# A change to a kernel

A Trainium2 kernel in raw Bass. Each change is traced through the code before it is run; then its result is given, and at the end why.

## The inputs

From the reference program:

~~~python
D_MODEL = 1024
BATCH = 1
SEQ = 512
DEPTH = 1
DEC_BATCH = 1
DEC_SEQ = 1024
PAST_LEN = 128
GRID_W = 64
N_Q_HEADS = 16
N_KV_HEADS = 4
HEAD_DIM = 64
Q_BLOCK = 128
ROPE_THETA = 10000.0
AXIS_DIM = HEAD_DIM // 2
Q_WIDTH = N_Q_HEADS * HEAD_DIM
KV_WIDTH = N_KV_HEADS * HEAD_DIM
SSM_WIDTH = 512
SSM_GROUP = 16
N_SSM_GROUPS = SSM_WIDTH // SSM_GROUP
SSM_STATE = 64
N_DIRECTIONS = 2
STEP_MIN = 1e-3
STEP_MAX = 1e-1
D_FF = 4 * D_MODEL
EPS = 1e-6
IN_WIDTH = Q_WIDTH + 2 * KV_WIDTH + SSM_WIDTH + 2 * D_MODEL
SPLIT_POINTS = (
    Q_WIDTH,
    Q_WIDTH + KV_WIDTH,
    Q_WIDTH + 2 * KV_WIDTH,
    Q_WIDTH + 2 * KV_WIDTH + SSM_WIDTH,
    Q_WIDTH + 2 * KV_WIDTH + SSM_WIDTH + D_MODEL,
)
kernel_name = "hybrid_gated_s5_axial_gqa_encoder"
_drawn_inputs = setup_inputs
def setup_inputs(seed: int = 0) -> dict:
    key = jax.random.key(seed)
    ks = jax.random.split(key, 24)
    f32 = jnp.float32
    def normal(k, shape, scale):
        return jax.random.normal(k, shape, f32) * scale
    n_idx = jnp.arange(SSM_STATE, dtype=f32)
    lam_shape = (DEPTH, N_DIRECTIONS, N_SSM_GROUPS, SSM_STATE)
    return {
        "x_prompt": jax.random.normal(ks[0], (BATCH, SEQ, D_MODEL), f32),
        "x_sample": jax.random.normal(ks[1], (DEC_BATCH, DEC_SEQ, D_MODEL), f32),
        "norm_mix": 1.0 + normal(ks[2], (DEPTH, D_MODEL), 0.02),
        "w_in": normal(ks[3], (DEPTH, D_MODEL, IN_WIDTH), D_MODEL ** -0.5),
        "q_norm": 1.0 + normal(ks[4], (DEPTH, HEAD_DIM), 0.02),
        "k_norm": 1.0 + normal(ks[5], (DEPTH, HEAD_DIM), 0.02),
        "w_attn_proj": normal(ks[6], (DEPTH, Q_WIDTH, D_MODEL), Q_WIDTH ** -0.5),
        "ssm_lambda_re": -0.5 + normal(ks[7], lam_shape, 0.01),
        "ssm_lambda_im": math.pi * n_idx + normal(ks[8], lam_shape, 0.01),
        "ssm_log_step": jax.random.uniform(ks[9], (DEPTH, N_DIRECTIONS, N_SSM_GROUPS), f32,
                                           math.log(STEP_MIN), math.log(STEP_MAX)),
        "ssm_b_re": normal(ks[10], (DEPTH, N_DIRECTIONS, N_SSM_GROUPS, SSM_STATE, SSM_GROUP), SSM_GROUP ** -0.5),
        "ssm_b_im": normal(ks[11], (DEPTH, N_DIRECTIONS, N_SSM_GROUPS, SSM_STATE, SSM_GROUP), SSM_GROUP ** -0.5),
        "ssm_c_re": normal(ks[12], (DEPTH, N_DIRECTIONS, N_SSM_GROUPS, SSM_GROUP, SSM_STATE), SSM_STATE ** -0.5),
        "ssm_c_im": normal(ks[13], (DEPTH, N_DIRECTIONS, N_SSM_GROUPS, SSM_GROUP, SSM_STATE), SSM_STATE ** -0.5),
        "ssm_d": normal(ks[14], (DEPTH, SSM_WIDTH), 1.0),
        "w_glu_a": normal(ks[15], (DEPTH, SSM_WIDTH, D_MODEL), SSM_WIDTH ** -0.5),
        "w_glu_b": normal(ks[16], (DEPTH, SSM_WIDTH, D_MODEL), SSM_WIDTH ** -0.5),
        "w_out": normal(ks[17], (DEPTH, D_MODEL, D_MODEL), D_MODEL ** -0.5),
        "norm_mlp": 1.0 + normal(ks[18], (DEPTH, D_MODEL), 0.02),
        "w_ff1": normal(ks[19], (DEPTH, D_MODEL, D_FF), D_MODEL ** -0.5),
        "w_ff2": normal(ks[20], (DEPTH, D_FF, D_MODEL), D_FF ** -0.5),
    }
def setup_inputs(seed=0):
    import zlib
    import numpy as np
    out = dict(_drawn_inputs(seed))
    spreads = {}
    factors = {'norm_mix': 8.0, 'q_norm': 8.0, 'k_norm': 8.0, 'ssm_lambda_re': 8.0, 'norm_mlp': 3.251}
    for name, (base, spread) in spreads.items():
        noise = np.random.default_rng([zlib.crc32(name.encode()), seed]).standard_normal(out[name].shape)
        drawn = base * np.exp(spread * noise) if base else spread * noise
        out[name] = __import__('jax').numpy.asarray(drawn.astype(out[name].dtype))
    for name, factor in factors.items():
        out[name] = (out[name] * factor).astype(out[name].dtype)
    return out
~~~

## The kernel

This version passes the check below. Parts that the changes do not touch are left out, as marked.

~~~python
import math
from contextlib import ExitStack
import numpy as np
import concourse.bass as bass
from concourse import mybir
ALU = mybir.AluOpType
ACT = mybir.ActivationFunctionType
AX = mybir.AxisListType
F32 = mybir.dt.float32
F32R = mybir.dt.float32r
P = 128
D_MODEL = 1024
D_FF = 4096
HEAD = 64
NQ, NKV = 16, 4
LEN_A, LEN_B = 512, 1024
TOK = LEN_A + LEN_B
BLK = 512
NBLK = TOK // BLK
KD = D_MODEL // P
EPS = 1e-6
GRID_W = 64
ROPE_THETA = 10000.0
CHUNK = 8
GROUPS, GC, STATE = 32, 16, 64
LN_EXP = "natural_log_exp_and_others"
Q_T, K_T, V_T, U_T, GA_T, GS_T = 0, 8, 10, 12, 16, 24
PROJ_T = 32
def f32(ap):
    return ap.bitcast(F32)
def alone(eng, turn):
    eng.sem_inc(turn, 1)
def three_products(pe, out, whi, wlo, xhi, xlo, start, stop):
# ... lines 34 to 46 stand in the diff
        eps = sb("p1_eps", [P, 1])
        ones = sb("p1_ones", [P, P])
        w_raw = [sb(f"p1_wraw{s}", [P, KD, P]) for s in range(2)]
# ... lines 50 to 59 stand in the diff
        sq_used = sem("p1_sq_used")
        ln_done = sem("p1_ln_done")
        rs_ready = sem("p1_rs_ready")
        xhi_ready = sem("p1_xhi_ready")
        xlo_ready = sem("p1_xlo_ready")
        whi_ready = sem("p1_whi_ready")
        wlo_ready = sem("p1_wlo_ready")
# ... lines 67 to 317 stand in the diff
    with ExitStack() as ctx:
        sb = lambda name, shape, dt=F32: ctx.enter_context(nc.sbuf_tensor(name, shape, dt))
        sem = lambda name: ctx.enter_context(nc.semaphore(name))
        G = GROUPS
        lam = sb("s_lam", [P, 2, G])
        lstep = sb("s_lstep", [P, G])
        bb_in = sb("s_b", [P, 2, G, GC])
        cc = sb("s_c", [P, 2, G, GC])
        dd = sb("s_d", [GC, G])
        sign = sb("s_sign", [P, 1])
        ident = sb("s_ident", [P, P])
        half_pi = sb("s_half_pi", [P, 1])
        z = sb("s_z", [P, 2, G])
        tmp = sb("s_tmp", [P, 4, G])
        ang = sb("s_ang", [P, 2, G])
        mag = sb("s_mag", [P, G])
        ratio = sb("s_ratio", [P, G])
# ... lines 335 to 362 left out
        ps = ctx.enter_context(nc.psum_tensor("s_ps", [P, 8, BLK], F32))
        S_BANK, Y_BANK, W_BANK = 0, 4, 6
# ... lines 365 to 388 left out
        with nc.Block() as block:
            @block.sync
            def _(sp):
                for dst, src in ((lam, lam_d), (lstep, step_d), (bb_in, b_d), (cc, c_d), (dd, d_d),
                                 (sign, sign_d), (ident, ident_d)):
                    sp.dma_start(dst[:], src).then_inc(par_in, 16)
# ... lines 395 to 418 left out
            def _(act):
                act.wait_ge(par_in, 16 * 7)
                act.activation(lstep[:], lstep[:], ACT.Exp).then_inc(a_done, 1)
                act.wait_ge(angle_ready, 1)
                act.activation(mag[:], z[:, 0], ACT.Exp).then_inc(polar_ready, 1)
                act.activation(ratio[:], z[:, 0], ACT.Exp, scale=float(CHUNK)).then_inc(polar_ready, 1)
                act.activation(unit[:, 0, 1], ang[:, 0], ACT.Sin).then_inc(polar_ready, 1)
                act.activation(unit[:, 0, 0], ang[:, 1], ACT.Sin, scale=-1.0,
                               bias=half_pi[:, 0:1]).then_inc(polar_ready, 1)
                for h in range(2):
                    if h:
                        act.wait_ge(s_done, NB)
                    for i in range(2 * HALF // 4):
                        act.wait_ge(t_done, h * (2 * HALF // 4) + i + 1)
                        j, g0 = divmod(4 * i, HALF)
                        act.activation(in_w[:, j, g0:g0 + 4],
                                       ps[:, W_BANK + i % 2].rearrange("p (g c) -> p g c", g=4),
                                       ACT.Copy).then_inc(t_read, 1)
                    if h:
                        act.wait_ge(y_out[0], 16 * 2 * CHUNK)
                    for b in range(NB):
                        act.wait_ge(y_done, h * NB + b + 1)
                        act.activation(y[:, b * BATCH:(b + 1) * BATCH].rearrange("p (b g) k -> p b g k", b=2),
                                       ps[:, Y_BANK:Y_BANK + 2, 0:2 * NCH].rearrange("p b (g k) -> p b g k", g=2),
                                       ACT.Gelu_apprx_tanh).then_inc(y_ready, 1)
            @block.gpsimd
            def _(pool):
# ... lines 446 to 475 left out
            def _(dve):
# ... lines 477 to 491 left out
                pair = lambda t: (t[:, 0], t[:, 1])
# ... lines 493 to 555 left out
                for h in range(2):
# ... lines 557 to 575 left out
                    for i in range(HALF // 4):
                        g4 = slice(4 * i, 4 * i + 4)
                        view = lambda b: ps[0:GC, b].rearrange("p (g l c) -> p g l c", g=4, l=8)
# ... lines 579 to 589 left out
                    for b in range(NB):
# ... lines 591 to 615 left out
                        hr, hi = hs[b % 2]
# ... lines 617 to 628 left out
            def _(pe):
# ... lines 630 to 689 left out
        sb = lambda name, shape, dt=F32: ctx.enter_context(nc.sbuf_tensor(name, shape, dt))
        sem = lambda name: ctx.enter_context(nc.semaphore(name))
# ... lines 692 to 706 left out
        ps = ctx.enter_context(nc.psum_tensor("a_ps", [P, 8, BLK], F32))
# ... lines 708 to 713 left out
        stored = [sem(f"a_stored{s}") for s in range(2)]
# ... lines 715 to 724 left out
        ln_done = sem("a_ln_done")
# ... lines 726 to 790 left out
            def _(pool):
                pool.sem_inc(plo_done, QKP)
                with pool.Fori(0, STEPS // QKP) as i:
                    for s in range(QKP):
                        pool.wait_ge(phi_done, QKP * i + (s + 1))
                        pool.wait_ge(pv_done, QKP * i + (s + 1))
                        pool.tensor_tensor(p_lo[s][:], p32[s][:], f32(p_hi[s][:]),
                                           ALU.subtract).then_inc(plo_done, 1)
# ... lines 799 to 946 left out
def tail(nc, mix, proj, x_t, w_tail, gain, ones_d, y_t):
    with ExitStack() as ctx:
        sb = lambda name, shape, dt=F32: ctx.enter_context(nc.sbuf_tensor(name, shape, dt))
        sem = lambda name: ctx.enter_context(nc.semaphore(name))
# ... lines 951 to 957 left out
        w_raw = [sb(f"t_wraw{s}", [P, KD, P]) for s in range(2)]
        w_hi = [sb(f"t_whi{s}", [P, KD, P], F32R) for s in range(2)]
        w_lo = [sb(f"t_wlo{s}", [P, KD, P], F32R) for s in range(2)]
# ... lines 961 to 966 left out
        rs = sb("t_rs", [P, BLK])
        gn = sb("t_gain", [P, KD])
        eps = sb("t_eps", [P, 1])
        ones = sb("t_ones", [P, P])
        ps = ctx.enter_context(nc.psum_tensor("t_ps", [P, 8, BLK], F32))
        A_BANK, G_BANK, O_BANK, F1_BANK, F2_BANK, MEAN = 0, 2, 6, 0, 2, 4
        const_in = sem("t_const_in")
        eps_set = sem("t_eps_set")
        act_turn = sem("t_act_turn")
        w_in_s = [sem(f"t_w_in{s}") for s in range(2)]
# ... lines 977 to 982 left out
        whi_ready = sem("t_whi_ready")
        wlo_ready = sem("t_wlo_ready")
        summed = sem("t_summed")
# ... lines 986 to 994 left out
        sq_ready = sem("t_sq_ready")
        sq_used = sem("t_sq_used")
        ln_done = sem("t_ln_done")
        rs_ready = sem("t_rs_ready")
# ... lines 999 to 1009 left out
        with nc.Block() as block:
            @block.sync
            def _(sp):
# ... lines 1013 to 1061 left out
            def _(pool):
                pool.sem_inc(wlo_ready, 2)
                with pool.Fori(0, NBLK * TAIL_T // 2 + 1) as i:
                    for s in range(2):
                        pool.wait_ge(whi_ready, 2 * i + (s + 1))
                        pool.wait_ge(w_in_s[s], 16 * i + 16)
                        pool.tensor_tensor(w_lo[s][:], w_raw[s][:], f32(w_hi[s][:]),
                                           ALU.subtract).then_inc(wlo_ready, 1)
            @block.scalar
            def _(act):
# ... lines 1072 to 1083 left out
                with act.Fori(0, NBLK) as b:
                    act.preload_act_table(ACT.Sigmoid)
                    act.wait_ge(summed, b * TAIL_T + 2)
                    for c in range(6):
                        s = c % 2
                        act.wait_ge(mix_in[s], b * 48 + (c // 2 + 1) * 16)
                        dst = h_hi[:, 2 * c:2 * c + 2] if c < 4 else y_hi[:, 2 * c - 8:2 * c - 6]
# ... lines 1091 to 1106 left out
                    with act.Fori(0, KD // 2) as i:
                        for s in range(2):
# ... lines 1109 to 1112 left out
                            act.activation(h_hi[:, m], x1[:, m], ACT.Identity,
                                           scale=gn[:, bass.ds(m, 1)]).then_inc(hhi_ready, 1)
# ... lines 1115 to 1117 left out
                    for kind, q, j0 in SECT:
                        def pair(i, first=False):
                            for s in range(2):
                                j = 2 * i + (j0 + s)
                                f = 2 * i + (QUART * q + s)
                                if kind == "f1":
                                    act.wait_ge(summed, b * TAIL_T + j + 3)
                                    act.wait_ge(tsq_ready, b * (4 * QUART) + f + 1)
                                    act.activation(ta[s][:], ps[:, F1_BANK + s],
                                                   ACT.Relu).then_inc(relu_ready, 1)
                                w_high(b, j + 2, s)
                                if kind == "f1":
                                    if first and s == 0:
                                        act.wait_ge(sq_used, b * KD + KD + 2)
                                        act.activation(rs[:], ps[:, MEAN], ACT.Ln,
                                                       bias=eps[:, 0:1]).then_inc(ln_done, 1)
                                        act.wait_ge(ln_done, b + 1)
                                        act.activation(rs[:], rs[:], ACT.Exp,
                                                       scale=-0.5).then_inc(rs_ready, 1)
                                    act.wait_ge(t_ready, b * (4 * QUART) + f + 1)
                                    alone(act, act_turn)
                                    act.activation(a_hi[q % 2][:, 2 * i + s], tb[s][:],
                                                   ACT.Square).then_inc(ahi_ready, 1)
# ... lines 1141 to 1148 left out
            def _(dve):
# ... lines 1150 to 1153 left out
                for s_ in (merged32, mlo_ready, tsq_ready):
                    dve.sem_inc(s_, 1)
                dve.wait_ge(const_in, 32)
                with dve.Fori(0, NBLK) as b:
                    for c in range(6):
                        dst, hi = ((h_lo[:, 2 * c:2 * c + 2], h_hi[:, 2 * c:2 * c + 2]) if c < 4 else
                                   (y_lo[:, 2 * c - 8:2 * c - 6], y_hi[:, 2 * c - 8:2 * c - 6]))
                        dve.wait_ge(mixhi_ready, b * 6 + c + 1)
                        dve.tensor_tensor(dst, g_raw[c % 2][:], f32(hi), ALU.subtract).then_inc(mixlo_ready, 1)
                    with dve.Fori(0, KD // 2) as i:
                        for s in range(2):
                            mm = b * KD + 2 * i + s
                            dve.wait_ge(sg_ready, mm + 2)
                            dve.wait_ge(summed, b * TAIL_T + 4 * i + (2 * s + 3))
                            dve.wait_ge(mhi_ready, mm + 1)
                            dve.wait_ge(mlo_ready, mm + 1)
                            dve.tensor_tensor(ta[s][:], ps[:, A_BANK + s], sg[s][:, 0],
                                              ALU.mult).then_inc(merge_step, 1)
                            dve.wait_ge(sgb_ready, mm + 1)
                            dve.tensor_tensor(tb[s][:], ps[:, G_BANK + 2 * s], sgb[s][:],
                                              ALU.mult).then_inc(merge_step, 1)
                            dve.wait_ge(merge_step, mm * 3 + 8)
                            dve.tensor_tensor(tb[s][:], tb[s][:], sg[s][:, 1], ALU.mult).then_inc(merge_step, 1)
                            dve.wait_ge(merge_step, mm * 3 + 9)
                            dve.tensor_tensor(tc[s][:], ta[s][:], tb[s][:], ALU.add).then_inc(merged32, 1)
                            dve.wait_ge(mhi_ready, mm + 2)
                            dve.tensor_tensor(a_lo[0][:, 2 * i + s], tc[s][:], f32(a_hi[0][:, 2 * i + s]),
                                              ALU.subtract).then_inc(mlo_ready, 1)
                    with dve.Fori(0, KD // 2) as i:
                        for s in range(2):
                            m = 2 * i + s
                            dve.wait_ge(x1_in, b * 16 + 16)
                            dve.wait_ge(summed, b * TAIL_T + 2 * i + (S2 + s + 3))
                            dve.tensor_tensor(x1[:, m], ps[:, O_BANK + s], x1[:, m],
                                              ALU.add).then_inc(x1_ready, 1)
                            dve.wait_ge(hhi_ready, b * KD + m + 1)
                            dve.scalar_tensor_tensor(h_lo[:, m], x1[:, m], gn[:, bass.ds(m, 1)],
                                                     f32(h_hi[:, m]), ALU.mult,
                                                     ALU.subtract).then_inc(hlo_ready, 1)
                    for kind, q, j0 in SECT:
                        with dve.Fori(0, PAIRS) as i:
                            for s in range(2):
                                n = 2 * i + s
                                f = b * (4 * QUART) + 2 * i + (QUART * q + s)
                                if kind == "f1":
                                    if (q, s) == (0, 0):
                                        dve.wait_ge(rs_ready, b + 1)
                                    dve.wait_ge(relu_ready, f + 3)
                                    dve.wait_ge(ahi_ready, f + 1)
                                    dve.tensor_tensor(tb[s][:], ta[s][:], rs[:], ALU.mult).then_inc(t_ready, 1)
# ... lines 1204 to 1209 left out
                                    dve.tensor_tensor(a_lo[q % 2][:, n], tc[s][:], f32(a_hi[q % 2][:, n]),
                                                      ALU.subtract).then_inc(alo_ready, 1)
                                else:
                                    dve.wait_ge(summed, b * TAIL_T + 2 * i + (j0 + s + 3))
                                    if q:
                                        dve.wait_ge(f2_added, f - 5)
                                    dve.tensor_tensor(x1[:, n], ps[:, F2_BANK + s], x1[:, n],
                                                      ALU.add).then_inc(f2_added, 1)
            @block.tensor
            def _(pe):
                pe.sem_inc(summed, 2)
                pe.sem_inc(sq_used, 2)
                pe.wait_ge(const_in, 32)
                def weights(b, j):
                    pe.wait_ge(whi_ready, b * TAIL_T + j + 1)
                    pe.wait_ge(wlo_ready, b * TAIL_T + j + 3)
                def product(bank, s, x_hi, x_lo, k0=0, n=KD, each=None, done=True):
                    for k in range(n):
                        if each:
                            each(k)
                        mm = three_products(pe, ps[:, bank], w_hi[s][:, k0 + k], w_lo[s][:, k0 + k],
                                            x_hi[:, k], x_lo[:, k], k == 0, k == n - 1)
                    if done:
                        mm.then_inc(summed, 1)
                def add_square(b, k, s):
                    pe.wait_ge(sq_ready, b * KD + k + 1)
                    pe.matmul(ps[:, MEAN], ones[:], sgb[s][:], start=isinstance(k, int) and k == 0,
                              stop=isinstance(k, int) and k == KD - 1, skip_group_check=True).then_inc(sq_used, 1)
                with pe.Fori(0, NBLK) as b:
# ... lines 1239 to 1261 left out
                    for kind, q, j0 in SECT:
                        def pair(i, first=False):
                            for s in range(2):
                                n = b * (4 * QUART) + 2 * i + (QUART * q + s)
                                weights(b, 2 * i + (j0 + s))
                                if kind == "f1":
                                    pe.wait_ge(relu_ready, n + 1)
                                    product(F1_BANK + s, s, h_hi, h_lo, each=(
                                        lambda k: pe.wait_ge(hlo_ready, b * KD + k + 1))
                                        if first and s == 0 else None)
                                    if first and s == 0 and q == 0:
                                        add_square(b, KD - 2, 0)
                                        add_square(b, KD - 1, 1)
                                else:
                                    pe.wait_ge(f2_added, n + 1)
                                    product(F2_BANK + s, s, a_hi[q % 2], a_lo[q % 2], each=(
                                        lambda k: pe.wait_ge(alo_ready, b * (4 * QUART) + QUART * q + k + 3))
                                        if first and s == 0 else None)
                        pair(0, True)
                        with pe.Fori(1, PAIRS) as i:
                            pair(i)
def encoder_layer(nc, ap, y_t):
    scratch = lambda name, shape: nc.dram_tensor(name, shape, F32).ap()
# ... lines 1285 to 1292 stand in the diff
              mix[0:8].rearrange("t p n -> (t p) n").rearrange("(h d) n -> h d n", d=HEAD))
    tail(nc, mix, proj, ap["x_t"], ap["w_tail_t"], ap["norm_mlp_t"], ap["model_mean"], y_t)
def tiles(w):
    k, m = w.shape
    return w.reshape(k // P, P, m // P, P).transpose(2, 1, 0, 3)
def tail_stream(w_attn, w_glu_a, w_glu_b, w_out, w_ff1, w_ff2):
    attn, f1 = tiles(w_attn), tiles(w_ff1)
    glu = np.concatenate([tiles(w_glu_a), tiles(w_glu_b)], 2)
    f2 = tiles(w_ff2).reshape(KD, P, D_FF // P // QUART, QUART, P).transpose(2, 0, 1, 3, 4)
    parts = [np.stack([attn, glu], 1).reshape(2 * KD, P, KD, P), tiles(w_out)]
    parts += [f1[QUART * q:QUART * (q + 1)] if kind == "f1" else f2[q] for kind, q in MLP_ORDER]
    return np.ascontiguousarray(np.concatenate(parts + [attn[:1], glu[:1]], 0))
def token_order(length):
    return np.arange(length).reshape(length // CHUNK, CHUNK).T.reshape(-1)
def rope_tables():
    axis = HEAD // 2
    inv = (ROPE_THETA ** (-np.arange(0, axis, 2, dtype=np.float32) / np.float32(axis))).astype(np.float32)
    out = []
    for length in (LEN_A, LEN_B):
        t = token_order(length)
        ang = np.concatenate([(t // GRID_W)[None, :].astype(np.float32) * inv[:, None],
                              (t % GRID_W)[None, :].astype(np.float32) * inv[:, None]], 0)
        cos, sin = np.repeat(np.cos(ang), 2, 0), np.repeat(np.sin(ang), 2, 0)
        sin[0::2] *= -1
        out.append(np.tile(np.stack([cos, sin], 1), (2, 1, 1)))
    return np.ascontiguousarray(np.concatenate(out, 2).astype(np.float32))
def layouts(v):
    lay = np.ascontiguousarray
# ... lines 1321 to 1323 left out
    two = lambda a, b: np.stack([g(a), g(b)])
    return {
        "x_t": lay(x.reshape(NBLK, BLK, KD, P).transpose(0, 3, 2, 1)),
        "w_in_t": lay(tiles(g("w_in"))),
        "norm_mix_t": lay(g("norm_mix").reshape(KD, P).T),
        "norm_mlp_t": lay(g("norm_mlp").reshape(KD, P).T),
        "qk_gain": lay(np.tile(np.stack([g("q_norm"), g("k_norm")], 1), (2, 1))),
# ... lines 1331 to 1343 left out
def kernel(**inputs):
# ... lines 1345 to 1354 left out
    for start, length in ((0, LEN_A), (LEN_A, LEN_B)):
        part = y[start:start + length].reshape(CHUNK, length // CHUNK, D_MODEL).transpose(1, 0, 2)
        out.append(np.ascontiguousarray(part.reshape(1, length, D_MODEL)))
    return tuple(out)
~~~

## The check

Each version is built for the chip and then run in the instruction-level simulator with its race detector on. The run must end, and the outputs must be finite and agree with the reference within bounds. A version can fail by a data race, a semaphore race, a deadlock, NaN or inf, wrong values, a read of memory that it has not written, or a refusal by the build. The simulator fills memory that was never written with NaN and refuses most reads of bytes that still belong to an earlier tile.

## Change 1, to the kernel above

~~~diff
--- before.py
+++ after.py
@@ -34,13 +34,16 @@
     pe.matmul(out, whi, xhi, start=start, stop=False)
     pe.matmul(out, whi, xlo, start=False, stop=False)
     return pe.matmul(out, wlo, xhi, start=False, stop=stop)
-def project(nc, x_t, w_in, gain, ones_d, proj):
+SWAP = [i ^ 1 for i in range(32)]
+QK_T = V_T
+def project(nc, x_t, w_in, gain, ones_d, qk_gain, head_mean_d, tables_d, proj, roped):
     with ExitStack() as ctx:
         sb = lambda name, shape, dt=F32: ctx.enter_context(nc.sbuf_tensor(name, shape, dt))
         sem = lambda name: ctx.enter_context(nc.semaphore(name))
-        x = sb("p1_x", [P, NBLK, KD, BLK])
         x_hi = sb("p1_xhi", [P, NBLK, KD, BLK], F32R)
         x_lo = sb("p1_xlo", [P, NBLK, KD, BLK], F32R)
+        x_slot = [sb(f"p1_x{s}", [P, KD, BLK]) for s in range(2)]
+        x = [x_slot[b % 2] for b in range(NBLK)]
         sq = sb("p1_sq", [P, 2, BLK])
         rs = sb("p1_rs", [P, TOK])
         g = sb("p1_gain", [P, KD])
@@ -50,10 +53,17 @@
         w_hi = [sb(f"p1_whi{s}", [P, KD, P], F32R) for s in range(2)]
         w_lo = [sb(f"p1_wlo{s}", [P, KD, P], F32R) for s in range(2)]
         stage = [sb(f"p1_stage{s}", [P, TOK]) for s in range(2)]
+        table = x_slot[1][:].rearrange("p k n -> p (k n)")[:, 0:2 * TOK].rearrange("p (x n) -> p x n", x=2)
+        head_gain = sb("p1_head_gain", [P, 2])
+        hmean = sb("p1_hmean", [P, P])
+        head_rs, qn, sw = (sb(f"p1_{n}", [P, 2, BLK]) for n in ("head_rs", "qn", "sw"))
+        r_hi, r_lo = (sb(f"p1_{n}", [P, 2, BLK], F32R) for n in ("r_hi", "r_lo"))
         acc = ctx.enter_context(nc.psum_tensor("p1_acc", [P, 6, BLK], F32))
         mean = ctx.enter_context(nc.psum_tensor("p1_mean", [P, 2, BLK], F32))
+        MEAN_BANK = (0, 1, 1)
         const_in = sem("p1_const_in")
-        x_in = [sem(f"p1_x_in{b}") for b in range(NBLK)]
+        rope_in = sem("p1_rope_in")
+        x_in = [sem(f"p1_x_in{b}") for b in range(4 + NBLK)]
         w_in_s = [sem(f"p1_w_in{s}") for s in range(2)]
         eps_set = sem("p1_eps_set")
         sq_ready = sem("p1_sq_ready")
@@ -67,251 +77,244 @@
         summed = sem("p1_summed")
         evicted = sem("p1_evicted")
         stored = [sem(f"p1_stored{s}") for s in range(2)]
+        hsq_ready = sem("p1_hsq_ready")
+        hmean_ready = sem("p1_hmean_ready")
+        hln_done = sem("p1_hln_done")
+        hrs_ready = sem("p1_hrs_ready")
+        qn_ready = sem("p1_qn_ready")
+        sw_ready = sem("p1_sw_ready")
+        cos_ready = sem("p1_cos_ready")
+        sin_ready = sem("p1_sin_ready")
+        sum_ready = sem("p1_sum_ready")
+        hi_ready = sem("p1_hi_ready")
+        lo_ready = sem("p1_lo_ready")
+        roped_out = [sem(f"p1_roped_out{s}") for s in range(2)]
+        dve_turn = sem("p1_dve_turn")
+        QK_PAIRS = QK_T // 2
+        PAIRS_ = PROJ_T // 2
+        NQK = NBLK * QK_T
+        cols = lambda b: slice(b * BLK, (b + 1) * BLK)
+        def all_pairs(eng, pair):
+            pair(0, False, True)
+            with eng.Fori(1, QK_PAIRS) as i:
+                pair(i, True, True)
+            pair(QK_PAIRS, True, False)
+            with eng.Fori(QK_PAIRS + 1, PAIRS_ - 1) as i:
+                pair(i, False, False)
+            pair(PAIRS_ - 1, False, False)
+        def is_first(i):
+            return isinstance(i, int) and i == 0
+        def has(i, r, behind, own):
+            return own if r >= 0 else behind
         with nc.Block() as block:
             @block.sync
             def _(sp):
                 def load_w(m, s):
                     sp.dma_start(w_raw[s][:], w_in[m]).then_inc(w_in_s[s], 16)
-                for s in range(2):
-                    sp.sem_inc(stored[s], 16)
                 sp.dma_start(g[:], gain).then_inc(const_in, 16)
-                sp.dma_start(ones[:], ones_d).then_inc(const_in, 16)
-                sp.dma_start(x[:, 0], x_t[0]).then_inc(x_in[0], 16)
+                for j in range(4):
+                    sp.dma_start(x[0][:, 2 * j:2 * j + 2], x_t[0][:, 2 * j:2 * j + 2]).then_inc(x_in[j], 16)
+                    if j == 0:
+                        sp.dma_start(ones[:], ones_d).then_inc(const_in, 16)
                 load_w(0, 0)
                 load_w(1, 1)
-                for b in range(1, NBLK):
-                    sp.dma_start(x[:, b], x_t[b]).then_inc(x_in[b], 16)
-                def pair(i, more):
+                sp.dma_start(x[1][:], x_t[1]).then_inc(x_in[4], 16)
+                sp.dma_start(hmean[:], head_mean_d).then_inc(rope_in, 16)
+                sp.dma_start(head_gain[:], qk_gain).then_inc(rope_in, 16)
+                sp.wait_ge(xlo_ready, KD)
+                sp.dma_start(x[2][:], x_t[2]).then_inc(x_in[5], 16)
+                sp.wait_ge(xlo_ready, 2 * KD)
+                sp.dma_start(table, tables_d).then_inc(rope_in, 16)
+                def pair(i, behind, own):
                     for s in range(2):
-                        if more:
-                            sp.wait_ge(wlo_ready, 2 * i + s + 3)
+                        if not isinstance(i, int) or i < PAIRS_ - 1:
+                            sp.wait_ge(wlo_ready, 2 * i + (s + 1))
                             load_w(2 * i + s + 2, s)
-                        sp.wait_ge(evicted, 6 + 3 * (2 * i + s + 1))
-                        sp.dma_start(proj[2 * i + s], stage[s][:]).then_inc(stored[s], 16)
-                with sp.Fori(0, PROJ_T // 2 - 1) as i:
-                    pair(i, True)
-                pair(PROJ_T // 2 - 1, False)
+                        if behind:
+                            for b in range(NBLK):
+                                r = 3 * s + b - 6
+                                sp.wait_ge(lo_ready, 6 * i + (r + 1))
+                                for l, part in enumerate((r_hi, r_lo)):
+                                    dst = roped[l].rearrange("(t h) d n -> t (h d) n", h=2)
+                                    sp.dma_start(dst[2 * i - 2 + s][:, cols(b)],
+                                                 f32(part[:, r % 2])).then_inc(roped_out[r % 2], 16)
+                        if not own:
+                            sp.wait_ge(evicted, 6 * i + (6 + 3 * s + 3))
+                            sp.dma_start(proj[2 * i + s], stage[s][:]).then_inc(stored[s], 16)
+                all_pairs(sp, pair)
                 for s in range(2):
-                    sp.wait_ge(stored[s], 16 * (PROJ_T // 2) + 16)
+                    sp.wait_ge(roped_out[s], 16 * NQK)
+                    sp.wait_ge(stored[s], 16 * (PAIRS_ - QK_PAIRS))
             @block.scalar
             def _(act):
                 act.preload_act_table_set(LN_EXP)
                 act.wait_ge(const_in, 32)
                 act.wait_ge(eps_set, 1)
+                def high(s, count):
+                    act.wait_ge(w_in_s[s], count)
+                    act.activation(w_hi[s][:], w_raw[s][:], ACT.Copy).then_inc(whi_ready, 1)
                 for b in range(NBLK):
-                    act.wait_ge(x_in[b], 16)
                     for k in range(KD):
-                        act.activation(x_hi[:, b, k], x[:, b, k], ACT.Identity,
+                        if b:
+                            act.wait_ge(x_in[3 + b], 16)
+                        else:
+                            act.wait_ge(x_in[k // 2], 16)
+                        act.activation(x_hi[:, b, k], x[b][:, k], ACT.Identity,
                                        scale=g[:, k:k + 1]).then_inc(xhi_ready, 1)
                         act.wait_ge(sq_used, b * KD + k + 1)
-                        act.activation(sq[:, k % 2], x[:, b, k], ACT.Square).then_inc(sq_ready, 1)
+                        act.activation(sq[:, k % 2], x[b][:, k], ACT.Square).then_inc(sq_ready, 1)
                     if b < 2:
-                        act.wait_ge(w_in_s[b], 16)
-                        act.activation(w_hi[b][:], w_raw[b][:], ACT.Copy).then_inc(whi_ready, 1)
+                        high(b, 16)
                     act.wait_ge(sq_used, 2 + (b + 1) * KD)
-                    act.activation(rs[:, b * BLK:(b + 1) * BLK], mean[:, b % 2], ACT.Ln,
+                    act.activation(rs[:, cols(b)], mean[:, MEAN_BANK[b]], ACT.Ln,
                                    bias=eps[:, 0:1]).then_inc(ln_done, 1)
                     act.wait_ge(ln_done, b + 1)
-                    act.activation(rs[:, b * BLK:(b + 1) * BLK], rs[:, b * BLK:(b + 1) * BLK],
+                    act.activation(rs[:, cols(b)], rs[:, cols(b)],
                                    ACT.Exp, scale=-0.5).then_inc(rs_ready, 1)
-                with act.Fori(1, PROJ_T // 2) as i:
-                    for s in range(2):
-                        act.wait_ge(w_in_s[s], 16 * i + 16)
-                        act.wait_ge(summed, 6 + 3 * (2 * i + s - 1))
-                        act.activation(w_hi[s][:], w_raw[s][:], ACT.Copy).then_inc(whi_ready, 1)
+                def pair(i, behind, own):
+                    first, last = is_first(i), isinstance(i, int) and i == PAIRS_ - 1
+                    for r in range(6):
+                        if has(i, r, behind, own):
+                            act.wait_ge(evicted, 6 * i + (6 + r + 1))
+                            if not first or r >= 2:
+                                act.wait_ge(hmean_ready, 6 * i + (r - 1))
+                            act.activation(sq[:, r % 2], stage[r // 3][:, cols(r % 3)],
+                                           ACT.Square).then_inc(hsq_ready, 1)
+                        k = r - 1
+                        if has(i, k, behind, own):
+                            act.wait_ge(hmean_ready, 6 * i + (k + 1))
+                            if not first or k >= 2:
+                                act.wait_ge(qn_ready, 6 * i + (k - 1))
+                            act.activation(head_rs[:, k % 2], mean[:, k % 2], ACT.Ln,
+                                           bias=eps[:, 0:1]).then_inc(hln_done, 1)
+                            act.wait_ge(hln_done, 6 * i + (k + 1))
+                            act.activation(head_rs[:, k % 2], head_rs[:, k % 2], ACT.Exp,
+                                           scale=-0.5).then_inc(hrs_ready, 1)
+                        k = r - 2
+                        if has(i, k, behind, own):
+                            act.wait_ge(sum_ready, 6 * i + (k + 1))
+                            if not first or k >= 2:
+                                act.wait_ge(roped_out[k % 2], 96 * i + 32 * (k // 2))
+                            act.activation(r_hi[:, k % 2], qn[:, k % 2], ACT.Copy).then_inc(hi_ready, 1)
+                        if r % 3 == 2 and not last:
+                            s = r // 3
+                            act.wait_ge(summed, 6 * i + (3 * s + 3))
+                            high(s, 16 * i + 32)
+                all_pairs(act, pair)
+            @block.gpsimd
+            def _(pool):
+                pool.wait_ge(rope_in, 48)
+                with pool.Fori(0, QK_PAIRS) as i:
+                    for r in range(6):
+                        pool.wait_ge(sw_ready, 6 * i + (r + 1))
+                        pool.tensor_tensor(sw[:, r % 2], sw[:, r % 2], table[:, 1, cols(r % 3)],
+                                           ALU.mult).then_inc(sin_ready, 1)
             @block.vector
             def _(dve):
                 dve.memset(eps[:], EPS).then_inc(eps_set, 1)
-                dve.sem_inc(wlo_ready, 2)
                 dve.sem_inc(evicted, 6)
-                def low(m, s):
-                    dve.wait_ge(whi_ready, m + 1)
+                def low(s, count):
+                    dve.wait_ge(whi_ready, count)
                     dve.tensor_tensor(w_lo[s][:], w_raw[s][:], f32(w_hi[s][:]),
                                       ALU.subtract).then_inc(wlo_ready, 1)
-                def evict(m, i, s, b):
-                    dve.wait_ge(summed, 6 + 3 * m + b + 1)
-                    if b == 0:
-                        dve.wait_ge(stored[s], 16 * i + 16)
-                    dve.tensor_tensor(stage[s][:, b * BLK:(b + 1) * BLK], acc[:, 3 * s + b],
-                                      rs[:, b * BLK:(b + 1) * BLK], ALU.mult).then_inc(evicted, 1)
                 dve.wait_ge(const_in, 32)
                 for b in range(NBLK):
                     for k in range(KD):
                         dve.wait_ge(xhi_ready, b * KD + k + 1)
-                        dve.scalar_tensor_tensor(x_lo[:, b, k], x[:, b, k], g[:, k:k + 1],
+                        dve.wait_ge(sq_ready, b * KD + k + 1)
+                        dve.scalar_tensor_tensor(x_lo[:, b, k], x[b][:, k], g[:, k:k + 1],
                                                  f32(x_hi[:, b, k]), ALU.mult,
                                                  ALU.subtract).then_inc(xlo_ready, 1)
-                    if b == 0:
-                        low(0, 0)
-                dve.wait_ge(rs_ready, NBLK)
-                def pair(i, more):
-                    for s in range(2):
-                        m = 2 * i + s
-                        if s == 0 or more:
-                            if s == 1:
-                                dve.wait_ge(w_in_s[0], 16 * i + 32)
-                            else:
-                                dve.wait_ge(w_in_s[1], 16 * i + 16)
-                            dve.wait_ge(summed, 3 * m + 6)
-                            low(m + 1, 1 - s)
-                        for b in range(NBLK):
-                            evict(m, i, s, b)
-                with dve.Fori(0, PROJ_T // 2 - 1) as i:
-                    pair(i, True)
-                pair(PROJ_T // 2 - 1, False)
+                    if b < 2:
+                        low(b, b + 1)
+                dve.wait_ge(rope_in, 48)
+                def rope(i, r, kind):
+                    n, s, tok = 6 * i, r % 2, cols(r % 3)
+                    early = is_first(i) and r < 2
+                    dve.wait_ge(hrs_ready, n + (r + 1))
+                    if not early:
+                        dve.wait_ge(lo_ready, n + (r - 1))
+                    dve.scalar_tensor_tensor(qn[:, s], stage[r % 6 // 3][:, tok], head_gain[:, kind:kind + 1],
+                                             head_rs[:, s], ALU.mult, ALU.mult).then_inc(qn_ready, 1)
+                    dve.wait_ge(qn_ready, n + (r + 1))
+                    alone(dve, dve_turn)
+                    dve.stream_shuffle(sw[:, s], qn[:, s], SWAP).then_inc(sw_ready, 1)
+                    dve.wait_ge(sw_ready, n + (r + 1))
+                    dve.tensor_tensor(qn[:, s], qn[:, s], table[:, 0, tok], ALU.mult).then_inc(cos_ready, 1)
+                    dve.wait_ge(cos_ready, n + (r + 1))
+                    dve.wait_ge(sin_ready, n + (r + 1))
+                    dve.tensor_tensor(qn[:, s], qn[:, s], sw[:, s], ALU.add).then_inc(sum_ready, 1)
+                    dve.wait_ge(hi_ready, n + (r + 1))
+                    dve.tensor_tensor(r_lo[:, s], qn[:, s], f32(r_hi[:, s]), ALU.subtract).then_inc(lo_ready, 1)
+                def pair(i, behind, own, kinds=(0, 0)):
+                    first, last = is_first(i), isinstance(i, int) and i == PAIRS_ - 1
+                    for r in range(6):
+                        s, b = divmod(r, NBLK)
+                        dve.wait_ge(summed, 6 * i + (r + 1))
+                        if b == 0 and not own and not (isinstance(i, int) and i == QK_PAIRS):
+                            dve.wait_ge(stored[s], 16 * i - 16 * QK_PAIRS)
+                        if first:
+                            dve.wait_ge(rs_ready, min(r + 1, NBLK))
+                        dve.tensor_tensor(stage[s][:, cols(b)], acc[:, r], rs[:, cols(b)],
+                                          ALU.mult).then_inc(evicted, 1)
+                        if has(i, r - 2, behind, own):
+                            rope(i, r - 2, kinds[int(r >= 2)])
+                        if b == 2 and not last:
+                            low(s, 2 * i + (s + 3))
+                pair(0, False, True)
+                with dve.Fori(1, K_T // 2) as i:
+                    pair(i, True, True)
+                pair(K_T // 2, True, True, (0, 1))
+                pair(QK_PAIRS, True, False, (1, 1))
+                with dve.Fori(QK_PAIRS + 1, PAIRS_ - 1) as i:
+                    pair(i, False, False)
+                pair(PAIRS_ - 1, False, False)
             @block.tensor
             def _(pe):
                 pe.sem_inc(sq_used, 2)
-                pe.sem_inc(summed, 6)
                 pe.wait_ge(const_in, 32)
-                for b in range(NBLK):
-                    if b == 2:
-                        pe.wait_ge(ln_done, 1)
-                    for k in range(KD):
-                        pe.wait_ge(sq_ready, b * KD + k + 1)
-                        pe.matmul(mean[:, b % 2], ones[:], sq[:, k % 2], start=(k == 0),
-                                  stop=(k == KD - 1)).then_inc(sq_used, 1)
-                with pe.Fori(0, PROJ_T // 2) as i:
-                    for s in range(2):
-                        m = 2 * i + s
-                        pe.wait_ge(whi_ready, m + 1)
-                        pe.wait_ge(wlo_ready, m + 3)
-                        for b in range(NBLK):
+                def head_mean(i, k):
+                    pe.wait_ge(hsq_ready, 6 * i + (k + 1))
+                    if is_first(i) and k < 2:
+                        pe.wait_ge(rs_ready, (1, 3)[k])
+                    else:
+                        pe.wait_ge(hln_done, 6 * i + (k - 1))
+                    pe.matmul(mean[:, k % 2], hmean[:], sq[:, k % 2], start=True,
+                              stop=True).then_inc(hmean_ready, 1)
+                def pair(i, behind, own):
+                    first = is_first(i)
+                    for r in range(6):
+                        s, b = divmod(r, NBLK)
+                        if first and r < NBLK:
+                            if b == 2:
+                                pe.wait_ge(ln_done, 2)
+                            for k in range(KD):
+                                pe.wait_ge(sq_ready, b * KD + k + 1)
+                                pe.matmul(mean[:, MEAN_BANK[b]], ones[:], sq[:, k % 2], start=(k == 0),
+                                          stop=(k == KD - 1)).then_inc(sq_used, 1)
                             pe.wait_ge(xlo_ready, KD * (b + 1))
-                            pe.wait_ge(evicted, 3 * m + b + 1)
-                            for k in range(KD):
-                                mm = three_products(pe, acc[:, 3 * s + b], w_hi[s][:, k], w_lo[s][:, k],
-                                                    x_hi[:, b, k], x_lo[:, b, k], k == 0, k == KD - 1)
-                            mm.then_inc(summed, 1)
-SWAP = [i ^ 1 for i in range(32)]
-def rope_prep(nc, proj, gains_d, head_mean_d, tables_d, roped):
-    with ExitStack() as ctx:
-        sb = lambda name, shape, dt=F32: ctx.enter_context(nc.sbuf_tensor(name, shape, dt))
-        sem = lambda name: ctx.enter_context(nc.semaphore(name))
-        two = lambda name, dt=F32: [sb(f"r_{name}{s}", [P, TOK], dt) for s in range(2)]
-        raw, sq, rs, qn, sw = (two(n) for n in ("raw", "sq", "rs", "qn", "sw"))
-        hi, lo = two("hi", F32R), two("lo", F32R)
-        table = sb("r_table", [P, 2, TOK])
-        gains = sb("r_gains", [P, 2])
-        hmean = sb("r_hmean", [P, P])
-        eps = sb("r_eps", [P, 1])
-        ps = ctx.enter_context(nc.psum_tensor("r_ps", [P, 2, 4, BLK], F32))
-        NT = V_T
-        const_in = sem("r_const_in")
-        eps_set = sem("r_eps_set")
-        dve_turn = sem("r_dve_turn")
-        raw_in = [sem(f"r_raw_in{s}") for s in range(2)]
-        out_done = [sem(f"r_out_done{s}") for s in range(2)]
-        sq_ready = sem("r_sq_ready")
-        mean_ready = sem("r_mean_ready")
-        ln_done = sem("r_ln_done")
-        rs_ready = sem("r_rs_ready")
-        qn_ready = sem("r_qn_ready")
-        sw_ready = sem("r_sw_ready")
-        cos_ready = sem("r_cos_ready")
-        sin_ready = sem("r_sin_ready")
-        sum_ready = sem("r_sum_ready")
-        hi_ready = sem("r_hi_ready")
-        lo_ready = sem("r_lo_ready")
-        with nc.Block() as block:
-            @block.sync
-            def _(sp):
-                for s in range(2):
-                    sp.sem_inc(out_done[s], 16)
-                sp.dma_start(gains[:], gains_d).then_inc(const_in, 16)
-                sp.dma_start(hmean[:], head_mean_d).then_inc(const_in, 16)
-                sp.dma_start(table[:], tables_d).then_inc(const_in, 16)
-                for s in range(2):
-                    sp.dma_start(raw[s][:], proj[s]).then_inc(raw_in[s], 16)
-                def pair(i, more):
-                    for s in range(2):
-                        t = 2 * i + s
-                        if more:
-                            sp.wait_ge(qn_ready, t + 2)
-                            sp.dma_start(raw[s][:], proj[t + 2]).then_inc(raw_in[s], 16)
-                        sp.wait_ge(lo_ready, t + 2)
-                        for l, part in enumerate((hi, lo)):
-                            sp.dma_start(roped[l].rearrange("(t h) d n -> t (h d) n", h=2)[t],
-                                         f32(part[s][:])).then_inc(out_done[s], 16)
-                with sp.Fori(0, NT // 2 - 1) as i:
-                    pair(i, True)
-                pair(NT // 2 - 1, False)
-                for s in range(2):
-                    sp.wait_ge(out_done[s], NT * 16 + 16)
-            @block.scalar
-            def _(act):
-                act.preload_act_table_set(LN_EXP)
-                act.sem_inc(rs_ready, 1)
-                act.wait_ge(eps_set, 1)
-                with act.Fori(0, NT // 2) as i:
-                    for s in range(2):
-                        t = 2 * i + s
-                        act.wait_ge(raw_in[s], 16 * i + 16)
-                        act.wait_ge(mean_ready, 2 * i + (s + 1))
-                        act.activation(sq[s][:], raw[s][:], ACT.Square).then_inc(sq_ready, 1)
-                        act.wait_ge(mean_ready, t + 2)
-                        act.wait_ge(qn_ready, 2 * i + (s + 1))
-                        act.activation(rs[s][:].rearrange("p (b n) -> p b n", b=NBLK), ps[:, s, 0:NBLK],
-                                       ACT.Ln, bias=eps[:, 0:1]).then_inc(ln_done, 1)
-                        act.wait_ge(ln_done, t + 1)
-                        act.activation(rs[s][:], rs[s][:], ACT.Exp, scale=-0.5).then_inc(rs_ready, 1)
-                        act.wait_ge(sum_ready, t + 1)
-                        act.wait_ge(out_done[s], 32 * i + 16)
-                        act.activation(hi[s][:], qn[s][:], ACT.Copy).then_inc(hi_ready, 1)
-            @block.gpsimd
-            def _(pool):
-                pool.wait_ge(const_in, 48)
-                with pool.Fori(0, NT // 2) as i:
-                    for s in range(2):
-                        t = 2 * i + s
-                        pool.wait_ge(sw_ready, t + 1)
-                        pool.tensor_tensor(sw[s][:], sw[s][:], table[:, 1], ALU.mult).then_inc(sin_ready, 1)
-            @block.vector
-            def _(dve):
-                dve.memset(eps[:], EPS).then_inc(eps_set, 1)
-                for sem_ in (qn_ready, lo_ready):
-                    dve.sem_inc(sem_, 1)
-                dve.wait_ge(const_in, 48)
-                def pair(i, kind):
-                    for s in range(2):
-                        t = 2 * i + s
-                        dve.wait_ge(rs_ready, t + 2)
-                        dve.wait_ge(lo_ready, 2 * i + (s + 1))
-                        dve.scalar_tensor_tensor(qn[s][:], raw[s][:], gains[:, kind:kind + 1], rs[s][:],
-                                                 ALU.mult, ALU.mult).then_inc(qn_ready, 1)
-                        dve.wait_ge(qn_ready, t + 2)
-                        alone(dve, dve_turn)
-                        dve.stream_shuffle(sw[s][:], qn[s][:], SWAP).then_inc(sw_ready, 1)
-                        dve.wait_ge(sw_ready, t + 1)
-                        dve.tensor_tensor(qn[s][:], qn[s][:], table[:, 0], ALU.mult).then_inc(cos_ready, 1)
-                        dve.wait_ge(cos_ready, t + 1)
-                        dve.wait_ge(sin_ready, t + 1)
-                        dve.tensor_tensor(qn[s][:], qn[s][:], sw[s][:], ALU.add).then_inc(sum_ready, 1)
-                        dve.wait_ge(hi_ready, t + 1)
-                        dve.tensor_tensor(lo[s][:], qn[s][:], f32(hi[s][:]), ALU.subtract).then_inc(lo_ready, 1)
-                with dve.Fori(0, K_T // 2) as i:
-                    pair(i, 0)
-                pair(K_T // 2, 1)
-            @block.tensor
-            def _(pe):
-                pe.sem_inc(mean_ready, 1)
-                pe.wait_ge(const_in, 48)
-                with pe.Fori(0, NT // 2) as i:
-                    for s in range(2):
-                        pe.wait_ge(sq_ready, 2 * i + (s + 1))
-                        pe.wait_ge(rs_ready, 2 * i + (s + 1))
-                        for b in range(NBLK):
-                            mm = pe.matmul(ps[:, s, b], hmean[:], sq[s][:, b * BLK:(b + 1) * BLK],
-                                           start=True, stop=True)
-                        mm.then_inc(mean_ready, 1)
+                        if b == 0:
+                            pe.wait_ge(whi_ready, 2 * i + (s + 1))
+                            pe.wait_ge(wlo_ready, 2 * i + (s + 1))
+                        pe.wait_ge(evicted, 6 * i + (r + 1))
+                        for k in range(KD):
+                            mm = three_products(pe, acc[:, r], w_hi[s][:, k], w_lo[s][:, k],
+                                                x_hi[:, b, k], x_lo[:, b, k], k == 0, k == KD - 1)
+                        mm.then_inc(summed, 1)
+                        if first and r == 2:
+                            pe.wait_ge(rope_in, 48)
+                            head_mean(0, 0)
+                            head_mean(0, 1)
+                        elif not (first and r < 2) and has(i, r - 1, behind, own):
+                            head_mean(i, r - 1)
+                all_pairs(pe, pair)
 CH_A, CH_B = LEN_A // CHUNK, LEN_B // CHUNK
 NCH = CH_A + CH_B
 HALF = GROUPS // 2
 BATCH = 4
 TWO_PI = 2 * math.pi
 C1 = 6.28125
-C2 = float(np.float32(TWO_PI - C1).view(np.uint32) & np.uint32(0xfffff000)) * 0 + float(
-    (np.float32(TWO_PI - C1).view(np.uint32) & np.uint32(0xfffff000)).view(np.float32))
+C2 = float((np.float32(TWO_PI - C1).view(np.uint32) & np.uint32(0xfffff000)).view(np.float32))
 C3 = TWO_PI - C1 - C2
 ROUND = 1.5 * 2.0 ** 23
 def state_space(nc, proj, lam_d, step_d, b_d, c_d, d_d, sign_d, ident_d, mix):
@@ -1285,8 +1288,8 @@
     proj = scratch("proj_scratch", [PROJ_T, P, TOK])
     roped = scratch("roped_scratch", [2, NQ + NKV, HEAD, TOK])
     mix = scratch("mix_scratch", [12, P, TOK])
-    project(nc, ap["x_t"], ap["w_in_t"], ap["norm_mix_t"], ap["model_mean"], proj)
-    rope_prep(nc, proj, ap["qk_gain"], ap["head_mean"], ap["rope"], roped)
+    project(nc, ap["x_t"], ap["w_in_t"], ap["norm_mix_t"], ap["model_mean"], ap["qk_gain"],
+            ap["head_mean"], ap["rope"], proj, roped)
     state_space(nc, proj, ap["lam"], ap["log_step"], ap["ssm_b"], ap["ssm_c"], ap["ssm_d_t"],
                 ap["direction"], ap["identity"], mix)
     attention(nc, roped, proj, ap["identity"],
~~~

### Trace

1. Hunks in order.
- `project` gains `qk_gain`, `head_mean_d`, `tables_d` and `roped`. `x` shrinks from three blocks to two slots, `x_slot[b % 2]`.
- New buffers: `table` (a view of `x_slot[1]`), `head_gain`, `hmean`, `head_rs`, `qn`, `sw`, `r_hi`, `r_lo`. `MEAN_BANK = (0, 1, 1)`; `x_in` has 7 entries.
- About 15 new semaphores, plus `all_pairs`, `is_first`, `has`.
- sync: x block 0 in four pieces, block 2 into slot 0, the table over slot 1, roped stores, `proj` stores only for tiles 10..31. The presets of `stored`, `wlo_ready` and `summed` go.
- scalar, gpsimd, vector, tensor: head norm and rope are pipelined behind the products at lags 1 and 2.
- `rope_prep` is removed, `C2` loses a zero term, and the call site changes.

2. Space, bytes per partition: x_hi and x_lo 98304, slots 32768, sq 4096, rs 6144, three weight pairs 24576, stage 12288, head_rs/qn/sw 12288, r_hi/r_lo 8192, small ones about 1070. The total is near 199.7 thousand. The Trainium skill (SBUF) gives about 208 KiB usable, 212992. PSUM is 6 + 2 banks. Both fit.

3. Are slot reuses safe? Block 2 waits `xlo_ready, KD` = 8; the table waits for 16. The third reader of a block is Square, and vector waits `sq_ready, b * KD + k + 1` before each x_lo, having already waited on `xhi_ready`. So `xlo_ready` 16 implies Identity, Square and x_lo of block 1 have completed. The table needs 3072 of 4096 floats. Block 0 uses `x_in[0..3]`, and blocks 1 and 2 use `x_in[4]` and `x_in[5]`, matching `x_in[3 + b]`. Closed by the `sq_ready` wait.

4. Startup on tensor. r=0: squares of block 0 into mean bank 0, xlo 8, whi 1, wlo 1, `evicted` 1 (preset 6), then the product. Scalar needs `sq_used` 11 at b=1,k=2, which comes after that product; the product needs only block 0 and `high(0,16)`, issued at the end of b=0. r=2 waits `ln_done` 2 before reusing bank 1; Ln of block 1 needs `sq_used` 18, met in r=1. No cycle there.

5. First head means. After product r=2, `head_mean(0,0)` needs rope_in 48 (table DMA after xlo 16), hsq 1 and rs_ready 1. hsq 1 needs evicted 7, which needs summed 1 and vector past x_lo. `head_mean(0,1)` needs hsq 2 and `rs_ready` 3, so Ln of block 2 has left bank 1. Scalar issues Square r=1 before it waits for hmean 1, needing evicted 8, and vector evicts r=0 and r=1 before any rope. Progress holds.

6. Steady lag at position r. Tensor: product r, then mean r-1 with hsq r and hln r-2. Scalar: Square r (evicted r, hmean r-1), Ln/Exp r-1 (hmean r, qn r-2), r_hi of r-2 (sum r-1). Vector: evict r, then rope r-2 (hrs r-1, supplied by scalar's previous position), then hi r-1 from scalar's present position. Scalar's present position needs evict r, already issued, and product r with its mean. Tensor's product r needs an eviction six positions older. Nothing points forward.

7. Does `low`/`high` close a loop? At i=0, r=2, scalar waits summed 3 and w_in_s[0] 32. Sync issued tile 2 after wlo 1. Vector then waits `low(0, 3)`, whi 3. Middle, i=7, s=1: tile 17 needs 16*7+32 = 144 = 9 loads of slot 1 (tiles 1,3,..,17). It matches. Sync's load of tile 17 comes after its store wait for tile 14, evicted 42+9 = 51, which needs only weights already loaded. At i=15 `last` skips both. w_raw is reloaded after `wlo_ready, 2i+s+1`, so both readers are done; w_hi is rewritten after `summed`.

8. Behind pairs. Sync at i=1 takes r=-6..-1, lo_ready 1..6, tiles 0 and 1. lo 5 and 6 come from `rope(1,-2)` and `rope(1,-1)` at positions 0 and 1 of pair 1, needing tile 2's product only; its weights were loaded in sync's pair 0. At i=5, `has` gives True for negative r only: mean -1, Ln -1, r_hi -2 and -1, rope -2 and -1. That totals 30 items, equal to gpsimd's 5*6.

9. Buffer parity. `r_hi` slot k%2 waits `96 * i + 32 * (k // 2)`; for i=1,k=-2 that is 64, the two earlier uses with two DMAs each. The next DMAs on that semaphore are issued only after this r_hi and its r_lo, so no later increment can fill the count. The Trainium skill (DMA) warns against partial counts when DMAs share a semaphore; here only the full sum of all issued is waited for. r_lo is covered through `hi_ready`. Final: 15*32 = 480 = 16*NQK. `rope_in` 48 is likewise the full sum of three.

10. `qn`, `sw`, `head_rs`, `sq`: qn is rewritten after lo of k-2, which follows hi_ready. The shuffle overwrites sw after the add of k-2 (sum, then hi, then lo). gpsimd's in-place multiply waits `sw_ready`, and the add waits `sin_ready` and `cos_ready`. head_rs waits `qn_ready` k-1; sq waits `hmean_ready` k-1. The Trainium skill (VectorE) says the drain does not protect a same-engine read after write: rope reads `stage` written by evict, but through hrs ← hmean ← hsq ← evicted; the in-place qn steps have their own waits.

11. `stage` overwrite. Evict(i,r) comes after rope(i-1,r), whose hrs wait implies Square has read it. rope(i,-2) reads `stage[4 // 3]` = stage[1] at position 0, before position 3 rewrites it. At i=5 no store is pending. At i=6 the wait is stored 16, the store of pair 5. Final stored: 16*11 with stores for i=5..15.

12. PSUM. Acc bank r is reused after evicted 6i+r+1 including the preset. Mean bank k%2 is reused after hln k-1; other engines touch different banks. Every head mean is a single start/stop matmul.

13. Values. Kinds: pairs 0..3 use gain 0; pair 4 uses (0,1), with the lagging pair 3 at 0 and its own at 1; pair 5's lag uses 1. K starts at tile 8 = pair 4. The destination `2*i-2+s` reaches 9 at i=5. `proj` tiles 0..9 are no longer written; printed offsets place V, U and gates from 10 up. Attention's and state_space's proj reads are left out, but the call passes q and k through `roped`. `C2` keeps its value. gpsimd touches only SBUF.

14. Weighing: no count, slot or order fails. The riskiest new access is the table DMA over x_slot[1], closed by `sp.wait_ge(xlo_ready, 2 * KD)` together with vector's `sq_ready` wait. Next is the r_hi reuse, closed by the exact `roped_out` count. The forecast is a pass.

Verdict before the run: it passes the check (chance of passing: 86 in 100).

### Result

The version deadlocked.

~~~text
DeadlockException: Deadlock detected!
simulate(): machine quiescent with 13 timeline(s) still parked — deadlock:
  Core 0: ACT waits for SP, SP waits for DVE, DVE waits for ACT.
  The program has branches, so an instruction said to be still to come may never run.
  Core 0: ACT is stuck at I-560 (Activation, kernel.py:198): p1_roped_out1 (Sem136) is 416 and must be >= 448. SP I-196 (DMACopy, kernel.py:139) would add 16, but comes 2 instructions after I-192, where SP is stuck; 3 more instructions would add to it.
  Core 0: SP is stuck at I-192 (DMACopy, kernel.py:143): p1_evicted (Sem121) is 38 and must be >= 39. DVE I-1032 (TensorTensor, kernel.py:258) would add 1, but c
~~~

## Trying a fix

Both outstanding counts belong to pair 5, the only pair with `behind` true and `own` false. Scalar's `p1_roped_out1` 448 is 96*5 - 32, the wait before `r_hi` at k=-1: it needs both stores of r=-3. Sync issues those under s=1, but is stuck under s=0 at `evicted` 39 = 30 + 6 + 3, for the `proj` store the change put between the two halves. The 39th count is the eviction at r=2. At r=1 vector first runs `rope(5, -1)`, whose `hi_ready` 30 is the very `r_hi` that scalar withholds. The message is cut inside sync's entry, where it names vector's instruction; the code gives that last link. A repair must issue all six roped store pairs before sync waits for pair 5's evictions. Reordering sync suffices and keeps the buffers and counts.

~~~diff
--- before.py
+++ after.py
@@ -139,5 +139,6 @@
                                     sp.dma_start(dst[2 * i - 2 + s][:, cols(b)],
                                                  f32(part[:, r % 2])).then_inc(roped_out[r % 2], 16)
-                        if not own:
+                    if not own:
+                        for s in range(2):
                             sp.wait_ge(evicted, 6 * i + (6 + 3 * s + 3))
                             sp.dma_start(proj[2 * i + s], stage[s][:]).then_inc(stored[s], 16)
~~~

The stores of r=-3 now need only `lo_ready` 28 and the weight loads, whose `wlo_ready` 11 and 12 come from pair 4. So `roped_out[1]` reaches 448, `r_hi` and `rope(5, -1)` proceed, and `evicted` 39 follows. In later pairs the slot-1 load moves ahead of the first `proj` store, still behind its own `wlo_ready`; `stored` counts and space stay unchanged. The main risk is a fault after pair 5 that the deadlock hid, so a pass is likely. Chance of passing: 87 in 100.

The patched version passed the check.

The pass confirms that the cycle in pair 5 is gone and that the check finds no later fault; the patched version was not run on a chip. The patch cures the fault. In pairs 5 to 14 the first `proj` store now queues behind the slot-1 load; vector reaches that load's `wlo_ready` count before the eviction that the store waits for. "must issue all six" is false: before 39, only the stores of r=-3 had to move; those of r=-2 and r=-1 could follow.

## Why change 1 failed

An in-order queue deadlocks when an increment that another engine needs sits behind a wait that cannot be met until that other engine goes on. The rule comes from the code and the message. Before the change, `project` and `rope_prep` were separate, so no wait on `evicted` depended on a roped store. A chip would hang too (not run).

The trace in hindsight. Step 6 concluded "Nothing points forward" from tensor, scalar and vector alone, leaving out sync, although scalar waits on sync through `roped_out`. Step 8 ran sync's behind pair at `i=1`, where `own` is true and no `proj` store stands between the halves. At `i=5` it counted items but never walked sync's queue.

Step 9 evaluated the count at `i=1`, and step 14 called the reuse closed on the strength of it. That shows which stores are needed, not that sync can reach them.

Step 11 noted for `i=5` only that no store was pending. Step 7 inspected the `proj` wait at `i=7`, where no roped store is queued. Setting sync's wait at `i=5`, `s=0` beside scalar's `roped_out[1]` wait at `k=-1` and `rope(i, r - 2, ...)` at `r = 1`, ahead of the eviction at `r = 2`, would have shown the cycle in the printed code. Step 14 repeated the error in "no count, slot or order fails".

To carry over. When a software pipeline changes phase, walk every engine's queue through the transition trip, sync included. For each wait there, check that the increment it needs does not sit behind a wait that depends on it.
